# A change to a kernel

A Trainium2 kernel in raw Bass. Each change is traced through the code before it is run; then its result is given, and at the end why.

## The inputs

From the reference program:

~~~python
D_MODEL = 1024
BATCH = 1
SEQ = 256
DEPTH = 1
N_MEM = 256
A_HEADS = 8
A_HEAD_DIM = 64
A_WIDTH = A_HEADS * A_HEAD_DIM
IDX_HEADS = 8
IDX_DIM = 64
TOPK_MAX = 256
Q_BLOCK = 128
CONV_WIDTH = 512
CONV_K = 3
X_HEADS = 4
X_HEAD_DIM = D_MODEL // X_HEADS
D_FF = 2816
ROPE_THETA = 10000.0
EPS = 1e-6
SPLITS = (A_WIDTH, A_HEAD_DIM, A_HEAD_DIM, IDX_HEADS * IDX_DIM, IDX_DIM, IDX_HEADS,
          CONV_WIDTH, CONV_WIDTH, CONV_WIDTH, D_MODEL, D_MODEL)
IN_WIDTH = (A_WIDTH + 2 * A_HEAD_DIM + IDX_HEADS * IDX_DIM + IDX_DIM + IDX_HEADS
            + 3 * CONV_WIDTH + 2 * D_MODEL)
DEPTH_2 = 2
N_A_LAYERS = DEPTH_2 // 2
N_B_LAYERS = DEPTH_2 - N_A_LAYERS
HEAD_DIM = 64
RWKV_HEADS = D_MODEL // HEAD_DIM
D_DECAY_LORA = max(32, int(round(1.8 * D_MODEL ** 0.5 / 32)) * 32)
D_AAA_LORA = max(32, int(round(1.8 * D_MODEL ** 0.5 / 32)) * 32)
D_MV_LORA = max(32, int(round(1.3 * D_MODEL ** 0.5 / 32)) * 32)
GN_EPS = 64e-5
N_Q_HEADS = D_MODEL // HEAD_DIM
def setup_inputs(seed=0):
    out = dict(first_inputs(seed))
    for name, value in second_inputs(seed + 1).items():
        if name != "x":
            out[name + "_2"] = value
    return out
def setup_inputs(seed=0):
    import zlib
    import numpy as np
    out = dict(_drawn_inputs(seed))
    spreads = {}
    factors = {'ffn2_post_g': 3.524,
     'ln_mix_2': 4.888,
     'ln_mlp_2': 3.497,
     'a_w1_2': 8.0,
     'a_w2_2': 8.0,
     'a_a1_2': 4.767,
     'a_a2_2': 4.774,
     'a_gn_g_2': 30.122,
     'a_gn_b_2': 31.937,
     'kv_norm_2': 8.0,
     'k_gain_2': 8.0,
     'b_q_gain_2': 8.0,
     'b_sinks_2': 200.0}
    for name, (base, spread) in spreads.items():
        noise = np.random.default_rng([zlib.crc32(name.encode()), seed]).standard_normal(out[name].shape)
        drawn = base * np.exp(spread * noise) if base else spread * noise
        out[name] = __import__('jax').numpy.asarray(drawn.astype(out[name].dtype))
    for name, factor in factors.items():
        out[name] = (out[name] * factor).astype(out[name].dtype)
    return out
~~~

## The kernel

This version passes the check below. Parts that the changes do not touch are left out, as marked.

~~~python
from contextlib import ExitStack
import numpy as np
import concourse.bass as bass
from concourse import mybir
F32 = mybir.dt.float32
F32R = mybir.dt.float32r
U8 = mybir.dt.uint8
ALU = mybir.AluOpType
ACT = mybir.ActivationFunctionType
AX = mybir.AxisListType.X
P = 128
SEQ = 256
# ... lines 13 to 17 left out
HD = 64
# ... lines 19 to 32 left out
DECAY = float(np.exp(-0.5))
# ... lines 34 to 46 left out
for _n, _w in (("ident", 128), ("cos", 64), ("sin", 64), ("causal", 384), ("invalid", 384), ("dist", 384), ("tri", 129),
               ("ends", 2), ("upper", 512), ("pair", 128), ("ident64", 64)):
# ... lines 49 to 51 left out
LEVELS = 5
HALF = P // 2
def shape_constants():
    c = np.zeros((P, N_CONST), np.float32)
    def put(name, a):
        at, w = CONSTS[name]
        c[:, at:at + w] = a.reshape(P, w)
    i = np.arange(P)
    eye = np.eye(P, dtype=np.float32)
    put("ident", eye)
    inv = np.float32(10000.0) ** (-np.arange(0, HD, 2, dtype=np.float32) / np.float32(HD))
    ang = np.arange(SEQ, dtype=np.float32)[:, None] * inv[None, :]
    put("cos", np.cos(ang).reshape(NT, P, 32).transpose(1, 0, 2).astype(np.float32))
    put("sin", np.sin(ang).reshape(NT, P, 32).transpose(1, 0, 2).astype(np.float32))
    q = np.concatenate([np.repeat(i[:, None], P, 1), np.repeat(i[:, None] + P, SEQ, 1)], 1)
    k = np.concatenate([np.arange(P), np.arange(SEQ)])[None, :]
    put("causal", (k <= q).astype(np.float32))
    put("invalid", np.where(k <= q, 0.0, NONCAUSAL).astype(np.float32))
    dist = q - k
    put("dist", np.where((dist >= 0) & (dist < P), dist, BIG).astype(np.float32))
    s, t = i[:, None], i[None, :]
    before = np.arange(-1, P)[None, :]
# ... lines 74 to 80 stand in the diff
    lev = np.zeros((P, 2, LEVELS + 1, HALF), np.float32)
    for n in range(LEVELS + 1):
        b = 2 ** n
        same = r // (2 * b) == q // (2 * b)
        lev[:, 0, n], lev[:, 1, n] = same & (r // b < q // b), same & (r // b > q // b)
# ... lines 86 to 89 left out
    def one(self, sem=None):
        sem = self.results if sem is None else sem
        if isinstance(sem, Later):
            sem = sem.sem
        self.reached[sem.name] = self.reached.get(sem.name, 0) + 1
        self.last = (sem, self.reached[sem.name])
        return sem, 1
class Later:
    def __init__(self, sem, before):
        self.sem, self.before = sem, before
# ... lines 100 to 107 left out
    def add(self, src, slot=None, parts=None, width=512):
        c = len(self.src)
        slot = self.next if slot is None else slot % SPLIT_SLOTS
# ... lines 111 to 123 left out
def build(nc, a, out):
    with ExitStack() as ctx:
# ... lines 126 to 129 left out
        def sem(name):
            return ctx.enter_context(nc.semaphore(name))
# ... lines 132 to 146 left out
        levels = sb("levels", [P, 2, LEVELS + 1, HALF], U8)
# ... lines 148 to 152 left out
        acc = ps("acc", [P, NT, D])
        gp = ps("gp", [P, NT, 512])
# ... lines 155 to 158 left out
        ident = const("ident")
# ... lines 160 to 186 left out
        def split_hi_one(A, c, loaded, loaded_n, used_n, r, s, parts=None, n=512):
# ... lines 188 to 193 left out
            for n, (j, at, row) in enumerate(parts):
# ... lines 195 to 201 left out
        def split_lo_one(V, c, r, s, parts=None, n=512):
# ... lines 203 to 206 left out
            for n, (j, at, row) in enumerate(parts):
# ... lines 208 to 225 left out
        class Product:
            def __init__(self, w, kts, blocks, gain=None):
                self.blocks, self.kts, self.first = blocks, kts, []
                for c0, n in blocks:
                    self.first.append(len(plan.src))
                    for k in range(0, kts, 2):
                        parts = None if gain is None else [(j, slice(0, n), gain + k + j) for j in range(2)]
# ... lines 233 to 306 left out
        class ToColumns:
            turned, hi, done, done_plain = sem("turned"), sem("cols_hi"), sem("cols_done"), sem("plain_cols_done")
# ... lines 309 to 319 left out
            def pe_token(self, T, t, src, ready):
                T.e.wait_ge(*ready)
                for g in range(2):
# ... lines 323 to 325 left out
                    for k in range(4):
                        mm = T.e.transpose(tp[:, g, k * P:(k + 1) * P], src(t)[:, (4 * g + k) * P:(4 * g + k + 1) * P], ident)
                    mm.then_inc(*T.one(self.turned))
            def act_token(self, A, t, *targets):
                for k in range(self.kts):
                    A.e.wait_ge(self.turned, self.turned0 + 2 * t + k // 4 + 1)
# ... lines 332 to 345 left out
            def pe_wide(self, T, t, g, bank, src, ready):
                T.e.wait_ge(*ready)
                for k in range(4):
                    mm = T.e.transpose(bank[:, k * P:(k + 1) * P], src[:, (4 * g + k) * P:(4 * g + k + 1) * P], ident)
                mm.then_inc(*T.one(self.turned))
            def wide(self, x, t, g):
                return x[:, 4 * g:4 * g + 4, t * P:(t + 1) * P]
            def act_wide(self, A, t, g, bank, x):
                A.e.wait_ge(self.turned, self.turned0 + 2 * t + g + 1)
# ... lines 355 to 363 left out
            def pe_group(self, T, n, src):
                if n >= 2:
                    T.e.wait_ge(*self.done_at(2 * (n - 1)))
                for j in range(2):
                    for t in range(NT):
                        at = (2 * j + t) * P
                        mm = T.e.transpose(tp[:, n % 2, at:at + P], src(2 * n + j, t), ident)
                mm.then_inc(*T.one(self.turned))
# ... lines 372 to 376 left out
            def act_group(self, A, n, x, gain=None):
                A.e.wait_ge(self.turned, self.turned0 + n + 1)
# ... lines 379 to 391 left out
            def act_plain(self, A, x, gain):
                for k in range(self.kts):
                    A.e.wait_ge(self.turned, self.turned0 + k // 2 + 1)
# ... lines 395 to 397 left out
        class PreNorm:
            scaled = sem("norm_scaled")
            def __init__(self, gain, scratch, x, deferred=False, second=None):
                self.rms, self.turn = Rms(), ToColumns(plain=x is None, by_token=deferred, sets=1 if second is None else 2)
                self.gain, self.scratch, self.x, self.deferred = gain, scratch, x, deferred
                self.targets = [(x, gain)] + ([] if second is None else [second])
# ... lines 404 to 486 left out
        class FeedForward:
# ... lines 488 to 569 left out
            def act_middle_token(self, A, i, t):
                if self.gated:
                    A.e.activation(self.silu[:, t, 0:256], gp[:, t, 0:256], ACT.Silu, scale=self.norm.st[:, t:t + 1]).then_inc(self.acted, 1)
                else:
                    A.e.activation(self.silu[:, t, :], gp[:, t, :], ACT.Relu, scale=self.norm.st[:, t:t + 1]).then_inc(self.acted, 1)
# ... lines 575 to 746 left out
            def act_out_token(self, A, t):
                (hi, lo), turned = self.tail_at(t)
                A.e.wait_ge(self.tail_turned, self.tail0 + t + 1)
                A.e.activation(hi, turned, ACT.Copy).then_inc(self.tail_hi, 1)
            def dve_out_token(self, V, t):
                (hi, lo), turned = self.tail_at(t)
                V.e.wait_ge(self.tail_hi, self.tail0 + t + 1)
                V.e.tensor_tensor(lo, turned, hi.bitcast(F32), ALU.subtract).then_inc(self.tail_cols, 1)
# ... lines 755 to 804 left out
        class SetUp:
            def sp(self, sp):
                sp.dma_start(ident, a["consts"][:, 0:P]).then_inc(consts_loaded, 16)
# ... lines 808 to 821 left out
            def sp_rest(self, sp):
                sp.dma_start(consts[:, P:N_CONST], a["consts"][:, P:N_CONST]).then_inc(levels_loaded, 16)
                sp.dma_start(flat(0, 0, 2 * (LEVELS + 1) * HALF), a["levels"]).then_inc(levels_loaded, 16)
            def pe(self, T):
# ... lines 826 to 828 left out
                T.e.transpose(gp[:, 0, 0:n], gain_rows[0][0:n, :], ident[0:n, 0:n]).then_inc(*T.one(gains_turned))
                T.e.transpose(gp[:, 0, n:n + 48], gain_rows[1][0:48, :], ident[0:48, 0:48]).then_inc(*T.one(gains_turned))
            def act(self, A):
                A.e.wait_ge(gains_turned, 2)
                n = GAIN_SPLIT
                A.e.activation(gains[:, 0:n], gp[:, 0, 0:n], ACT.Copy).then_inc(*A.one(gains_ready))
                A.e.activation(gains[:, GAINS["mu"]:GAINS["mu"] + 48], gp[:, 0, n:n + 48], ACT.Copy).then_inc(*A.one(gains_ready))
# ... lines 836 to 839 left out
            def dve_levels(self, V):
                V.e.wait_ge(levels_loaded, 32)
                V.e.tensor_copy(levels[:, :, :, :].rearrange("p a l s -> p (a l s)"), flat(0, 0, 2 * (LEVELS + 1) * HALF)).then_inc(*V.one())
# ... lines 843 to 854 left out
        class Mix:
            BLOCKS = [(512, 512), (1024, 200), (0, 512), (GATE_C, 512), (CONV_IN, 512), (GATE_B, 512),
                      (G_A, 512), (G_A + 512, 512), (G_B, 512), (G_B + 512, 512)]
            def __init__(self):
# ... lines 859 to 868 left out
                self.taken, self.roped, self.turned, self.columns = sem(n + "taken"), sem(n + "roped"), sem(n + "turned"), sem(n + "columns")
# ... lines 870 to 921 left out
            def pe_rows_turn(self, T, bank, slot, at):
# ... lines 923 to 925 left out
                mm.then_inc(*T.one(self.turned))
            def pe_keys_turn(self, T, n, bank, slot, at):
# ... lines 928 to 930 left out
                mm.then_inc(*T.one(self.turned))
# ... lines 932 to 1082 left out
            def act_turned(self, A, n, bank, dst):
                A.e.wait_ge(self.turned, n)
# ... lines 1085 to 1273 left out
            def dve_o_rows(self, V, t):
# ... lines 1275 to 1280 left out
                V.e.tensor_tensor(by_head(self.o_row[t]), by_head(self.side(t)), s.unsqueeze(2).to_broadcast([P, A_HEADS, HD]), ALU.mult).then_inc(*V.one(self.normed))
# ... lines 1282 to 1303 left out
            def dve(self, V):
# ... lines 1305 to 1379 left out
                self.dve_gate_a(V, 1, self.ya1, lambda t: gp[:, t, :])
# ... lines 1381 to 1388 left out
        class MemoryAttention:
            def __init__(self):
# ... lines 1391 to 1398 left out
                self.taken, self.turned, self.columns = Later(mix.taken, 18), Later(mix.turned, 6), Later(mix.columns, 6)
# ... lines 1400 to 1408 left out
            def gp_bank(self, t):
                return gp[:, t, :]
# ... lines 1411 to 1435 left out
            def pe_turn(self, T, n, slot, free):
                T.e.wait_ge(*free)
                for j in range(2):
                    for t in range(NT):
                        k = 2 * (n % 4) + j
                        mm = T.e.transpose(tp[:, n % 2, (2 * j + t) * P:(2 * j + t + 1) * P], rows(slot)[:, t, k * P:(k + 1) * P], ident)
                mm.then_inc(*T.one(self.turned))
            def pe_logits(self, T, n):
                t, g = self.ORDER[n]
                for e in range(2):
                    head = 2 * g + e
                    for j in range(2):
                        mm = T.e.matmul(gp[:, n % 2, e * SEQ:(e + 1) * SEQ], self.q_cols[:, 2 * head + j, t * P:(t + 1) * P],
                                        self.k_cols[:, 2 * head + j, :], start=j == 0, stop=j == 1)
                mm.then_inc(*T.one(self.logit))
            def pe_probs(self, T, head):
# ... lines 1452 to 1454 left out
                for c in range(2):
                    for t in range(NT):
                        mm = T.e.transpose(tp[:, head % 2, (2 * c + t) * P:(2 * c + t + 1) * P], self.probs[:, t, head, c * P:(c + 1) * P], ident)
                mm.then_inc(*T.one(self.p_turned))
            def pe_values(self, T, head):
# ... lines 1460 to 1463 left out
                for j in range(2):
                    for c in range(2):
                        mm = T.e.matmul(gp[:, head % 2, j * SEQ:(j + 1) * SEQ], rows(3)[:, c, head * XHD + j * P:head * XHD + (j + 1) * P],
# ... lines 1467 to 1533 left out
            def act_turn(self, A, n):
                A.e.wait_ge(*stage(self.turned, n + 1))
                x, k = (self.k_cols if n < 4 else self.q_cols), 2 * (n % 4)
                A.e.activation(x[:, k:k + 2, :].rearrange("p k s -> p (k s)"), tp[:, n % 2, :], ACT.Copy).then_inc(*A.one(self.columns))
            def act_exp(self, A, n):
                t, g = self.ORDER[n]
                A.e.wait_ge(*stage(self.maxed, n + 1))
                for e in range(2):
                    head = 2 * g + e
                    at = 4 * t + head
                    A.e.activation(self.probs[:, t, head, :], gp[:, n % 2, e * SEQ:(e + 1) * SEQ], ACT.Exp, scale=XHD ** -0.5,
# ... lines 1545 to 1548 left out
            def act_o(self, A, head):
                A.e.wait_ge(*stage(self.o, head + 1))
                A.e.activation(XA[0][:, 2 * head:2 * head + 2, :].rearrange("p k s -> p (k s)"), gp[:, head % 2, :], ACT.Copy).then_inc(*A.one(self.o_hi))
# ... lines 1552 to 1628 left out
            def dve_max(self, V, n):
# ... lines 1630 to 1632 left out
                V.e.tensor_reduce(m, gp[:, n % 2, :].rearrange("p (h m) -> p h m", h=2), AX, ALU.max, negate=True).then_inc(*V.one())
                V.e.wait_ge(*V.last)
                V.e.tensor_scalar(m, m, XHD ** -0.5, None, ALU.mult).then_inc(*V.one(self.maxed))
            def dve_normed(self, V, n):
# ... lines 1637 to 1641 left out
                V.e.tensor_tensor(p, p, s.unsqueeze(2).to_broadcast([P, 2, SEQ]), ALU.mult).then_inc(*V.one(self.normed))
            def dve_o(self, V, head):
                V.e.wait_ge(*stage(self.o_hi, head + 1))
                at = slice(2 * head, 2 * head + 2)
                hi = XA[0][:, at, :].rearrange("p k s -> p (k s)").bitcast(F32)
                V.e.tensor_tensor(XA[1][:, at, :].rearrange("p k s -> p (k s)"), gp[:, head % 2, :], hi, ALU.subtract).then_inc(*V.one(self.o_done))
# ... lines 1648 to 1692 left out
        class TimeMix:
            R, K, V, W, A, G = range(6)
            GROUPS = R_HEADS // 4
            def __init__(self):
# ... lines 1697 to 1711 left out
                self.prev, self.prev_exp, self.rows_ready, self.turned = sem(n + "prev"), sem(n + "prev_exp"), sem(n + "rows_ready"), sem(n + "turned")
                self.cols, self.pairs, self.masked, self.a_mat = sem(n + "cols"), sem(n + "pairs"), sem(n + "masked"), sem(n + "a_mat")
                self.identity, self.first_x, self.first_y = sem(n + "identity"), sem(n + "first_x"), sem(n + "first_y")
                self.z, self.z_done = [sem(f"{n}z{x}") for x in range(2)], [sem(f"{n}z_done{x}") for x in range(2)]
                self.x, self.x_done = [sem(f"{n}x{x}") for x in range(2)], [sem(f"{n}x_done{x}") for x in range(2)]
                self.inv_y, self.inv_y_done = [sem(f"{n}inv_y{x}") for x in range(2)], [sem(f"{n}inv_y_done{x}") for x in range(2)]
                self.rhs, self.rhs_done, self.u, self.u_done = sem(n + "rhs"), sem(n + "rhs_done"), sem(n + "u"), sem(n + "u_done")
                self.carry, self.carry_done = sem(n + "carry"), sem(n + "carry_done")
                self.y, self.y_done, self.state, self.state_done = sem(n + "y"), sem(n + "y_done"), sem(n + "state"), sem(n + "state_done")
                self.g2_loaded, self.gate, self.centred, self.var = sem(n + "g2_loaded"), sem(n + "gate"), sem(n + "centred"), sem(n + "var")
                self.gn_rstd, self.bonus, self.y_rows, self.squared = sem(n + "gn_rstd"), sem(n + "bonus"), sem(n + "y_rows"), sem(n + "squared")
                self.taken = Later(mix.taken, 30)
                self.h_cols, self.xx, self.xs, self.xs_low = cols(0), cols(1), cols(7), cols(6)
                self.wa = flat(2, 0, 1024).rearrange("p (k n) -> p k n", k=KT)
                self.wa_mu = flat(5, 0, 1024).rearrange("p (k n) -> p k n", k=KT)
# ... lines 1727 to 1741 left out
                self.fm = [[place[:, 1024 * s:1024 * (s + 1)].rearrange("p (j a s) -> p j a s", j=2, a=4) for s in range(2)]
                           for place in (arena[1][:, :], xb[1])]
                self.mt = [place.rearrange("p (m a s) -> p m a s", m=4, a=4) for place in (arena[0][:, :], xb[0])]
                front = mid_f[1]
                self.x_inv = [by_head(flat(3, 0, 256)), by_head(front[:, 0:256])]
                self.y_inv = [by_head(flat(3, 256, 256)), by_head(front[:, 256:512])]
                self.z_buf = [by_head(gain_b[1][:, 512:768]), by_head(front[:, 512:768])]
                self.rhs_buf = [by_head(gain_b[1][:, 0:256]), by_head(flat(3, 1024, 256))]
                self.u_buf = [by_head(gain_b[1][:, 256:512]), by_head(flat(3, 1792, 256))]
# ... lines 1751 to 1802 left out
            def bank(self, q):
                if q == 1:
                    return lambda t: acc[:, t, 0:512]
                return lambda t: (tp if q in (3, 5) else gp)[:, t, :]
# ... lines 1807 to 1810 left out
            def part(self, x, t, g):
# ... lines 1812 to 1814 left out
            def dve_h_cols(self, V, g):
                at = GAINS["ln_mix"] + 4 * g
                V.e.wait_ge(*stage(self.h_turned, g + 1))
                V.e.tensor_tensor(self.part(self.h_cols, 0, g), self.turned_part(g), gains[:, at:at + 4].unsqueeze(2).to_broadcast([P, 4, P]),
# ... lines 1819 to 1826 left out
            def dve_mix_part(self, V, t, g):
                ks, at = slice(4 * g, 4 * g + 4), t * P
# ... lines 1829 to 1840 left out
            def dve_lo_part(self, V, t, g):
                V.e.wait_ge(self.mixed_hi, 2 * t + g + 1)
                V.e.tensor_tensor(self.part(XA[1], t, g), self.part(self.xs, t, g), self.part(XA[0], t, g).bitcast(F32), ALU.subtract).then_inc(*V.one(self.mixed_lo))
            def act_hi_part(self, A, t, g):
                A.e.wait_ge(self.mixed, 2 * t + g + 1)
                A.e.activation(self.part(XA[0], t, g), self.part(self.xs, t, g), ACT.Copy).then_inc(*A.one(self.mixed_hi))
# ... lines 1847 to 1857 left out
            def dve_fold(self, V):
                V.e.wait_ge(self.lora1_loaded, 64)
                for e, n in enumerate((self.W, self.A)):
                    at = GAINS["mu"] + 8 * n
                    V.e.tensor_tensor(self.wa_mu[:, :, 64 * e:64 * e + 64], self.wa[:, :, 64 * e:64 * e + 64],
                                      gains[:, at:at + 8].unsqueeze(2).to_broadcast([P, KT, 64]), ALU.mult).then_inc(*V.one(self.mixed if e else None))
# ... lines 1864 to 1915 left out
            def act_diag(self, A, t):
                A.e.wait_ge(self.pre.rms.ready, NT * self.pre.rms.n + t + 1)
                A.e.activation(self.scaled_ident[:, t, :], ident, ACT.Copy, scale=self.pre.rms.st[:, t:t + 1]).then_inc(*A.one(self.diag))
# ... lines 1919 to 1931 left out
            def pe_r_token(self, T, t, g):
                r = self.prods[0]
                T.e.wait_ge(self.mixed_lo, 2 * t + g + 1)
                for m in range(2 * g, 2 * g + 2):
                    c = r.first[0] + m
                    T.e.wait_ge(lo_done, c + 1)
                    for j in range(2):
                        k = 2 * m + j
                        mm = product(T.e, gp[:, t, :], XA, k, t, plan.split[c], j, 0, 512, k == 0, k == KT - 1)
                    if t == NT - 1:
                        mm.then_inc(chunk_used, 1)
            def pe_wa(self, T):
                T.e.wait_ge(self.lora1_loaded, 64)
                T.e.wait_ge(self.mixed, self.MADE_WA)
                for n, (w, x) in enumerate(((self.wa, self.h_cols), (self.wa_mu, self.xx))):
# ... lines 1947 to 1995 left out
            def pe_rows(self, T):
# ... lines 1997 to 2019 left out
                self.pe_sum(T, 0, lambda b: gp[:, b, :], const("tri")[:, 0:P], self.prev)
# ... lines 2021 to 2023 left out
                self.pe_sum(T, 1, lambda b: gp[:, b, :], const("tri")[:, 0:P], self.prev)
# ... lines 2025 to 2030 left out
            def dve_kk_raw(self, V, b):
# ... lines 2032 to 2034 left out
                V.e.tensor_tensor(self.kk_part(7, b), self.kk_part(5, b), gain_b[1][:, b * 512:(b + 1) * 512].unsqueeze(1).to_broadcast([P, NT, 512]),
# ... lines 2036 to 2042 left out
            def dve_kk_rows(self, V, b):
                V.e.wait_ge(self.kk_rstd, b + 1)
                x = self.by_row_head(self.kk_part(7, b))
                s = self.kk_stat(b).rearrange("p (t h) -> p t h", t=NT).unsqueeze(3).to_broadcast([P, NT, 8, HD])
# ... lines 2047 to 2083 left out
            def pool_rows(self, G):
                for b in range(2):
                    G.e.wait_ge(self.kk_ss, b + 1)
                    s = self.kk_stat(b)
                    G.e.tensor_tensor(s, s, half[:, 0:1].to_broadcast([P, 16]), ALU.pow).then_inc(*G.one(self.kk_rstd))
# ... lines 2089 to 2099 left out
            def act_prev(self, A, t):
                A.e.wait_ge(self.prev, t + 1)
                A.e.activation(rows(0)[:, t, :], gp[:, :, :].rearrange("p b n -> p (b n)"), ACT.Exp).then_inc(*A.one(self.prev_exp))
# ... lines 2103 to 2124 left out
                self.act_decays(A, 1)
                self.take_v_token(A, 0)
                self.act_prev(A, 1)
                A.e.wait_ge(*A.last)
                A.e.activation(self.decay_end, self.decay_end, ACT.Exp).then_inc(*A.one(self.decay_ready))
# ... lines 2130 to 2137 stand in the diff
                at = (4 * g + m) * HD
                return rows(slot)[:, t, at:at + HD]
            def pair_rows(self, slot, t, g, j):
                at = (2 * g + j) * P
                return rows(slot)[:, t, at:at + P]
            def pe_columns(self, T, u):
                s, i, t, g = self.place(u)
                if i:
                    T.e.wait_ge(self.z_done[s], LEVELS * i)
                    T.e.wait_ge(self.rhs_done, u - 1)
                else:
# ... lines 2149 to 2159 stand in the diff
                T.e.wait_ge(self.cols, 2 * (u + 1))
                if i:
                    T.e.wait_ge(self.y_done, u - 1)
                    T.e.wait_ge(self.state_done, min(u - 1, self.GROUPS))
                for j in range(2):
                    for a in range(2):
                        for e in range(2):
                            part = slice(e * HD, (e + 1) * HD)
                            mm = T.e.matmul(self.stream_banks(s)[2 * j + e][:, 256 * a:256 * a + 256], fm[part, j, 2 + a, :],
                                            fm[part, j, 0:2, :].rearrange("p a s -> p (a s)"), start=True, stop=True)
                            if a:
                                mm.then_inc(*T.one(self.pairs))
            def pe_a_mat(self, T, u):
                s, i, t, g = self.place(u)
# ... lines 2174 to 2183 stand in the diff
                s, i, t, g = self.place(u)
                if n == 0:
                    T.e.wait_ge(self.masked, 4 * u + 4)
# ... lines 2187 to 2194 stand in the diff
                if n == 0:
                    T.e.wait_ge(self.first_y, 2 * (u + 1))
# ... lines 2197 to 2208 stand in the diff
                if t:
                    T.e.wait_ge(self.state_done, u - self.GROUPS + 1)
                for j in range(2):
                    if t:
                        T.e.matmul(tp[:, s, j * P:(j + 1) * P], self.fm[i % 2][s][:, j, 0, :], self.s_buf[:, 2 * g + j, :], start=True, stop=True)
                    for m in (2 * j, 2 * j + 1):
                        mm = T.e.matmul(tp[:, s, m * HD:(m + 1) * HD], self.mt[s][:, m, 2, :], self.head_rows(6, t, g, m), start=t == 0, stop=True,
                                        skip_group_check=t > 0)
                mm.then_inc(*T.one(self.rhs))
            def pe_u_first(self, T, u):
                s, i, t, g = self.place(u)
# ... lines 2220 to 2238 stand in the diff
                T.e.wait_ge(self.u_done, 2 * u + 2)
                if t == 0:
                    for j in range(2):
                        dst = acc[:, s, j * P:(j + 1) * P]
                        T.e.matmul(dst, self.pair_rows(5, t, g, j), self.pair_rows(6, t, g, j), start=True, stop=False)
                        mm = T.e.matmul(dst, self.pair_rows(2, t, g, j), self.u_buf[s][:, 2 * j:2 * j + 2, :].rearrange("p m d -> p (m d)"),
                                        start=False, stop=True)
                    mm.then_inc(*T.one(self.state))
                for j in range(2):
                    if t:
                        T.e.matmul(acc[:, s, 512 + j * P:512 + (j + 1) * P], self.fm[i % 2][s][:, j, 1, :], self.s_buf[:, 2 * g + j, :], start=True, stop=True)
                    for m in (2 * j, 2 * j + 1):
                        dst = acc[:, s, 512 + m * HD:512 + (m + 1) * HD]
                        T.e.matmul(dst, self.mt[s][:, m, 3, :], self.head_rows(6, t, g, m), start=t == 0, stop=False, skip_group_check=t > 0)
                        mm = T.e.matmul(dst, self.mt[s][:, m, 1, :], self.u_buf[s][:, m, :], start=False, stop=True, skip_group_check=t > 0)
                mm.then_inc(*T.one(self.y))
            def spare_bank(self, n):
                return gp[:, 0, :] if n == 0 else tp[:, 0, :]
            def late_bank(self, n):
                return gp[:, 1, :] if n == 0 else tp[:, 1, :]
# ... lines 2259 to 2319 left out
            def act_columns(self, A, u):
# ... lines 2321 to 2323 left out
                for j in range(2):
                    A.e.wait_ge(self.turned, 2 * u + j + 1)
                    A.e.activation(self.fm[i % 2][s][:, j].rearrange("p a s -> p (a s)"), self.stream_banks(s)[2 + j], ACT.Copy).then_inc(*A.one(self.cols))
            def act_identity(self, A, u):
# ... lines 2328 to 2330 left out
                for dst in (self.y_inv[s], self.x_inv[s]):
                    A.e.activation(dst, const("ident64").unsqueeze(1).to_broadcast([P, 4, HALF]), ACT.Copy).then_inc(*A.one(self.identity))
            def act_z(self, A, u, n):
                s = u % 2
                A.e.wait_ge(self.z[s], LEVELS * (u // 2) + n + 1)
                A.e.activation(self.z_buf[s].rearrange("p m d -> p (m d)"), gp[:, s, 0:256], ACT.Copy).then_inc(*A.one(self.z_done[s]))
# ... lines 2337 to 2339 left out
            def act_u(self, A, u, c):
                s, at = u % 2, slice(c * HALF, (c + 1) * HALF)
                A.e.wait_ge(self.u, 2 * u + c + 1)
                A.e.activation(self.u_buf[s][at].rearrange("p m d -> p (m d)"), acc[at, s, 0:256], ACT.Copy).then_inc(*A.one(self.u_done))
# ... lines 2344 to 2386 left out
            def four(self, mask):
                return mask.unsqueeze(1).to_broadcast([P, 4, HALF])
            def dve_masks(self, V, u):
                s = u % 2
                for m in range(4):
                    V.e.wait_ge(self.pairs, 4 * u + m + 1)
                    V.e.tensor_tensor(self.mt[s][:, m].rearrange("p a s -> p (a s)"), self.stream_banks(s)[m], const("upper"), ALU.mult).then_inc(*V.one(self.masked))
            def dve_first(self, V, u):
                s = u % 2
                V.e.wait_ge(self.identity, 2 * (u + 1))
                V.e.wait_ge(self.a_mat, u + 1)
                for e in range(2):
# ... lines 2399 to 2408 stand in the diff
                    V.e.wait_ge(self.x[s], (LEVELS - 1) * i + n + 1)
                    V.e.copy_predicated(self.x_inv[s], self.four(levels[:, 1, n + 1, :]),
                                        acc[:, s, 512:768].rearrange("p (m s) -> p m s", m=4)).then_inc(*V.one(self.x_done[s]))
                V.e.wait_ge(self.inv_y[s], LEVELS * i + n + 1)
                V.e.copy_predicated(self.y_inv[s], self.four(levels[:, 0, n + 1, :]),
                                    acc[:, s, 0:256].rearrange("p (m s) -> p m s", m=4)).then_inc(*V.one(self.inv_y_done[s]))
# ... lines 2415 to 2422 stand in the diff
                    V.e.wait_ge(self.state, u + 1)
                    V.e.wait_ge(self.decay_ready, 1)
                    for j in range(2):
                        c = 2 * g + j
                        V.e.scalar_tensor_tensor(self.s_buf[:, c, :], acc[:, s, j * P:(j + 1) * P], self.decay_end[:, c:c + 1], const("pair"),
# ... lines 2428 to 2528 left out
            def gn_stat(self, s, n, by_head=False):
                t, h0, h1 = self.PARTS[n]
                s = s[:, 16 * t + h0:16 * t + h1]
                return s.unsqueeze(2).to_broadcast([P, h1 - h0, HD]) if by_head else s
            def act_gn(self, A, n):
                A.e.wait_ge(self.centred, n + 1)
                if n:
                    A.e.wait_ge(self.turned, 2 * self.UNITS)
# ... lines 2537 to 2566 left out
            def dve_bonus(self, V, t):
                hd = lambda x: x.rearrange("p (h d) -> p h d", d=HD)
                if t:
                    V.e.wait_ge(self.turned, 2 * self.UNITS)
                else:
                    V.e.wait_ge(self.y_done, self.GROUPS)
                w = self.bonus_w[:, 16 * t:16 * t + 16].unsqueeze(2).to_broadcast([P, 16, HD])
# ... lines 2574 to 2588 left out
            def pool_gn(self, G, n):
# ... lines 2590 to 2592 left out
                G.e.tensor_tensor(s, s, half[:, 0:1].to_broadcast([P, h1 - h0]), ALU.pow).then_inc(*G.one(self.gn_rstd))
# ... lines 2594 to 2610 left out
        class WindowAttention:
# ... lines 2612 to 2616 left out
            def __init__(self):
# ... lines 2618 to 2623 left out
                for m in range(2):
                    plan.add(self.kv_src(m), parts=[(j, slice(256 * i, 256 * i + 256), self.GKV + 4 * m + 2 * j + i) for j in range(2) for i in range(2)])
# ... lines 2626 to 2657 left out
            def add_q(self, b):
                for m in range(KT // 2):
                    plan.add(two_rows(a["b_wq_2"][0], 2 * m, 512 * b, 512), parts=[(j, slice(0, 512), self.GN + 2 * m + j) for j in range(2)])
# ... lines 2661 to 2676 left out
            def bank(self, n):
                return (gp[:, 0, :], gp[:, 1, :], tp[:, 0, :], tp[:, 1, :])[n]
            def q_bank(self, u):
                return acc[:, u % 2, (u // 2) * 512:(u // 2 + 1) * 512]
            def entry_bank(self, t, g):
                return tp[:, g, :] if t == 0 else gp[:, g, :]
# ... lines 2683 to 2696 left out
            def pool(self, G):
                self.rms.pool(G)
                for n, s in ((1, self.ss_q[:, 0:8]), (2, self.ss_q[:, 8:16]), (3, self.ss_k), (4, self.ss_q[:, 16:24]), (5, self.ss_q[:, 24:32])):
                    G.e.wait_ge(self.ss, n)
                    G.e.tensor_tensor(s, s, half[:, 0:1].to_broadcast([P, s.shape[1]]), ALU.pow).then_inc(*G.one(self.rstd))
# ... lines 2702 to 2714 left out
            def pe_kv(self, T, t):
                for m in range(2):
                    c = self.kv_first + m
                    T.e.wait_ge(lo_done, c + 1)
                    for j in range(2):
                        for i in range(2):
                            k = 4 * m + 2 * j + i
                            mm = product(T.e, gp[:, t, 0:256], XA, k, t, plan.split[c], j, 256 * i, 256, k == 0, k == KT - 1)
                    if t == NT - 1:
                        mm.then_inc(chunk_used, 1)
            def pe_turn_q(self, T, u, free):
                T.e.wait_ge(*stage(*free))
                T.e.wait_ge(self.q_rows, u + 1)
                for k in range(4):
                    mm = T.e.transpose(self.turn_bank(u)[:, k * P:(k + 1) * P], self.q_row[u % 2][:, k * P:(k + 1) * P], ident)
                mm.then_inc(*T.one(self.q_turned))
            def pe_logits(self, T, u, frees):
# ... lines 2732 to 2734 left out
                for i, heads in enumerate(self.PAIRS):
                    T.e.wait_ge(*stage(*frees[i]))
                    for j, head in enumerate(heads):
                        part = slice((head % 2) * HD, (head % 2 + 1) * HD)
                        mm = T.e.matmul(self.logit_bank(u, i)[:, j * keys:(j + 1) * keys], self.q_cols[u][part, head // 2, :],
                                        self.k_cols[part, kv, 0:keys], start=True, stop=True)
                    mm.then_inc(*T.one(self.logit))
            def pe_turn_p(self, T, u, frees):
                for n, (g, c) in enumerate(self.p_groups(u)):
                    T.e.wait_ge(*stage(self.exped, 9 * u + 4 * (g + 1)))
                    T.e.wait_ge(*stage(*frees[n]))
                    for j in range(4):
                        mm = T.e.transpose(self.p_bank(u, n)[:, j * P:(j + 1) * P], self.logits[u][:, 4 * g + j, c * P:(c + 1) * P], ident)
# ... lines 2748 to 2829 left out
            def act_take_kv(self, A):
                A.e.wait_ge(chunk_used, self.kv_first + 2)
                for t in range(NT):
                    A.e.activation(self.kv_rows[:, t, :], gp[:, t, 0:256], ACT.Copy, scale=self.rstd_at(t)).then_inc(*A.one(self.kv_taken))
# ... lines 2834 to 2902 left out
            def dve_q_rows(self, V, u):
# ... lines 2904 to 2906 left out
                V.e.scalar_tensor_tensor(self.by_head(self.q_row[u % 2]), self.by_head(self.q_bank(u)), self.rstd_at(u % 2),
                                         self.ss_q[:, 8 * u:8 * u + 8].unsqueeze(2).to_broadcast([P, 8, HD]), ALU.mult, ALU.mult).then_inc(*V.one(self.q_rows))
# ... lines 2909 to 2916 left out
            def dve_k_rows(self, V):
                V.e.wait_ge(self.rstd, self.SS_K)
                for t in range(NT):
                    k = self.by_head(self.kv_rows[:, t, 0:P])
                    V.e.wait_ge(*V.last)
                    V.e.tensor_tensor(k, k, self.ss_k[:, 2 * t:2 * t + 2].unsqueeze(2).to_broadcast([P, 2, HD]), ALU.mult).then_inc(*V.one())
                    V.e.wait_ge(*V.last)
                    for c in range(2):
                        V.e.tensor_tensor(self.k_twice[:, t, :, c, :], k, self.k_gain.unsqueeze(1).to_broadcast([P, 2, HD]), ALU.mult).then_inc(*V.one(self.k_rows if c else None))
# ... lines 2926 to 3135 left out
def kernel(**inputs):
# ... lines 3137 to 3139 left out
    consts, levels = shape_constants()
# ... lines 3141 to 3147 left out
~~~

## The check

Each version is built for the chip and then run in the instruction-level simulator with its race detector on. The run must end, and the outputs must be finite and agree with the reference within bounds. A version can fail by a data race, a semaphore race, a deadlock, NaN or inf, wrong values, a read of memory that it has not written, or a refusal by the build. The simulator fills memory that was never written with NaN and refuses most reads of bytes that still belong to an earlier tile.

## Change 1, to the kernel above

~~~diff
--- before.py
+++ after.py
@@ -74,7 +74,8 @@
     put("tri", -DECAY * ((s <= before).astype(np.float32) - (s < P // 2).astype(np.float32)))
     put("ends", -DECAY * np.stack([(i >= P // 2), (i < P // 2)], 1).astype(np.float32))
     strict, full = (s < t).astype(np.float32), (s <= t).astype(np.float32)
-    put("upper", np.stack([strict, full, strict, full], 1).astype(np.float32))
+    turned = np.roll(strict, HALF, 1)
+    put("upper", np.stack([turned, full, turned, full], 1).astype(np.float32))
     put("pair", (s // HALF == t // HALF).astype(np.float32))
     r, q = (i % HALF)[:, None], np.arange(HALF)[None, :]
     put("ident64", (r == q).astype(np.float32))
@@ -2130,8 +2131,9 @@
             UNITS = 2 * GROUPS
             def place(self, u):
                 return u % 2, u // 2, u // self.GROUPS, u % self.GROUPS
-            def halves(self):
-                return [(m, slice(c * HALF, (c + 1) * HALF)) for m in range(4) for c in range(2)]
+            def crossed(self):
+                first, second = slice(0, HALF), slice(HALF, P)
+                return (first, second), (second, first)
             def stream_banks(self, s):
                 return acc[:, s, 0:512], acc[:, s, 512:1024], gp[:, s, :], tp[:, s, :]
             def head_rows(self, slot, t, g, m):
@@ -2149,11 +2151,14 @@
                     T.e.wait_ge(self.prev_exp, NT)
                     T.e.wait_ge(*stage(self.taken, 11 + s))
                 T.e.wait_ge(self.rows_ready, t + 1)
+                def half_turn(j, at, there):
+                    return T.e.transpose(self.stream_banks(s)[2 + j][:, there], self.pair_rows(7, t, g, j)[at, :], ident[at, at])
                 for j in range(2):
-                    bank = self.stream_banks(s)[2 + j]
-                    for n, slot in enumerate((7, 4, 2, 5)):
-                        mm = T.e.transpose(bank[:, n * P:(n + 1) * P], self.pair_rows(slot, t, g, j), ident)
-                    mm.then_inc(*T.one(self.turned))
+                    half_turn(j, *self.crossed()[j])
+                for j in range(2):
+                    for n, slot in enumerate((4, 2, 5), 1):
+                        T.e.transpose(self.stream_banks(s)[2 + j][:, n * P:(n + 1) * P], self.pair_rows(slot, t, g, j), ident)
+                    half_turn(j, *self.crossed()[1 - j]).then_inc(*T.one(self.turned))
             def pe_pairs(self, T, u):
                 s, i, t, g = self.place(u)
                 fm = self.fm[i % 2][s]
@@ -2174,10 +2179,10 @@
                 fm = self.fm[i % 2][s]
                 T.e.wait_ge(self.masked, 4 * u + 2)
                 for j in range(2):
-                    for c in range(2):
+                    for at, there in self.crossed():
                         for e in range(2):
-                            part, at = slice(e * HD, (e + 1) * HD), slice(c * HALF, (c + 1) * HALF)
-                            mm = T.e.matmul(acc[at, s, e * 512 + j * HALF:e * 512 + (j + 1) * HALF], fm[part, j, 0, at], fm[part, j, 2, at],
+                            part = slice(e * HD, (e + 1) * HD)
+                            mm = T.e.matmul(acc[at, s, e * 512 + j * HALF:e * 512 + (j + 1) * HALF], fm[part, j, 0, there], fm[part, j, 2, at],
                                             start=True, stop=True)
                 mm.then_inc(*T.one(self.a_mat))
             def pe_z(self, T, u, n):
@@ -2187,8 +2192,9 @@
                     T.e.wait_ge(self.first_x, 2 * (u + 1))
                 else:
                     T.e.wait_ge(self.x_done[s], (LEVELS - 1) * i + n)
-                for m, at in self.halves():
-                    mm = T.e.matmul(gp[at, s, m * HALF:(m + 1) * HALF], self.mt[s][at, m, 0, at], self.x_inv[s][at, m, :], start=True, stop=True)
+                for m in range(4):
+                    for at, there in self.crossed():
+                        mm = T.e.matmul(gp[there, s, m * HALF:(m + 1) * HALF], self.mt[s][at, m, 0, there], self.x_inv[s][at, m, :], start=True, stop=True)
                 mm.then_inc(*T.one(self.z[s]))
             def pe_xy(self, T, u, n):
                 s, i, t, g = self.place(u)
@@ -2197,12 +2203,15 @@
                 else:
                     T.e.wait_ge(self.inv_y_done[s], LEVELS * i + n)
                 T.e.wait_ge(self.z_done[s], LEVELS * i + n + 1)
-                if n < LEVELS - 1:
-                    for m, at in self.halves():
-                        mm = T.e.matmul(acc[at, s, 512 + m * HALF:512 + (m + 1) * HALF], self.y_inv[s][at, m, :], self.z_buf[s][at, m, :], start=True, stop=True)
-                    mm.then_inc(*T.one(self.x[s]))
-                for m, at in self.halves():
-                    mm = T.e.matmul(acc[at, s, m * HALF:(m + 1) * HALF], self.z_buf[s][at, m, :], self.y_inv[s][at, m, :], start=True, stop=True)
+                for m in range(4):
+                    at_m = slice(m * HALF, (m + 1) * HALF)
+                    if n < LEVELS - 1:
+                        for at, there in self.crossed():
+                            mm = T.e.matmul(acc[at, s, 512:1024][:, at_m], self.y_inv[s][there, m, :], self.z_buf[s][there, m, :], start=True, stop=True)
+                        if m == 3:
+                            mm.then_inc(*T.one(self.x[s]))
+                    for at, there in self.crossed():
+                        mm = T.e.matmul(acc[there, s, 0:512][:, at_m], self.z_buf[s][there, m, :], self.y_inv[s][there, m, :], start=True, stop=True)
                 mm.then_inc(*T.one(self.inv_y[s]))
             def pe_rhs(self, T, u):
                 s, i, t, g = self.place(u)
@@ -2220,19 +2229,19 @@
                 T.e.wait_ge(self.inv_y_done[s], LEVELS * (i + 1))
                 T.e.wait_ge(self.rhs_done, u + 1)
                 for m in range(4):
-                    mm = T.e.matmul(acc[0:HALF, s, m * HD:(m + 1) * HD], self.y_inv[s][0:HALF, m, :], self.rhs_buf[s][0:HALF, m, :], start=True, stop=True)
+                    mm = T.e.matmul(acc[0:HALF, s, m * HD:(m + 1) * HD], self.y_inv[s][HALF:P, m, :], self.rhs_buf[s][HALF:P, m, :], start=True, stop=True)
                 mm.then_inc(*T.one(self.u))
             def pe_carry(self, T, u):
                 s = u % 2
                 T.e.wait_ge(self.u_done, 2 * u + 1)
                 for m in range(4):
-                    mm = T.e.matmul(acc[HALF:P, s, 512 + m * HD:512 + (m + 1) * HD], self.mt[s][0:HALF, m, 0, HALF:P], self.u_buf[s][0:HALF, m, :], start=True, stop=True)
+                    mm = T.e.matmul(acc[0:HALF, s, 512 + m * HD:512 + (m + 1) * HD], self.mt[s][0:HALF, m, 0, 0:HALF], self.u_buf[s][0:HALF, m, :], start=True, stop=True)
                 mm.then_inc(*T.one(self.carry))
             def pe_u_second(self, T, u):
                 s = u % 2
                 T.e.wait_ge(self.carry_done, u + 1)
                 for m in range(4):
-                    mm = T.e.matmul(acc[HALF:P, s, m * HD:(m + 1) * HD], self.y_inv[s][HALF:P, m, :], self.rhs_buf[s][HALF:P, m, :], start=True, stop=True)
+                    mm = T.e.matmul(acc[HALF:P, s, m * HD:(m + 1) * HD], self.y_inv[s][0:HALF, m, :], self.rhs_buf[s][0:HALF, m, :], start=True, stop=True)
                 mm.then_inc(*T.one(self.u))
             def pe_y(self, T, u):
                 s, i, t, g = self.place(u)
@@ -2399,10 +2408,9 @@
                     src = acc[:, s, e * 512:e * 512 + 2 * HALF].rearrange("p (j d) -> p j d", j=2)
                     V.e.copy_predicated(self.x_inv[s][:, e::2, :], levels[:, 1, 0, :].unsqueeze(1).to_broadcast([P, 2, HALF]), src).then_inc(*V.one(self.first_x))
                 V.e.wait_ge(self.masked, 4 * u + 4)
-                for c in range(2):
-                    at = slice(c * HALF, (c + 1) * HALF)
-                    V.e.copy_predicated(self.y_inv[s][at], levels[at, 0, 0, :].unsqueeze(1).to_broadcast([HALF, 4, HALF]),
-                                        self.mt[s][at, :, 0, at]).then_inc(*V.one(self.first_y))
+                for at, there in self.crossed():
+                    V.e.copy_predicated(self.y_inv[s][there], levels[at, 0, 0, :].unsqueeze(1).to_broadcast([HALF, 4, HALF]),
+                                        self.mt[s][at, :, 0, there]).then_inc(*V.one(self.first_y))
             def dve_xy(self, V, u, n):
                 s, i = u % 2, u // 2
                 if n < LEVELS - 1:
@@ -2415,8 +2423,8 @@
             def dve_carry(self, V, u):
                 s = u % 2
                 V.e.wait_ge(self.carry, u + 1)
-                r = self.rhs_buf[s][HALF:P].rearrange("p m d -> p (m d)")
-                V.e.tensor_tensor(r, r, acc[HALF:P, s, 512:768], ALU.add).then_inc(*V.one(self.carry_done))
+                r = self.rhs_buf[s][0:HALF].rearrange("p m d -> p (m d)")
+                V.e.tensor_tensor(r, r, acc[0:HALF, s, 512:768], ALU.add).then_inc(*V.one(self.carry_done))
             def dve_state(self, V, u):
                 s, i, t, g = self.place(u)
                 if t == 0:
~~~

### Trace

1. The hunks, in order.
- `shape_constants`: quarters 0 and 2 of `upper` become `np.roll(strict, HALF, 1)`; width stays 4 × 128 = 512.
- `halves` goes; `crossed` gives (0:64, 64:128) and (64:128, 0:64).
- `pe_columns`: slot 7 is transposed in two half transposes per bank (`gp[:, s]`, `tp[:, s]`); `turned` still counts once per j.
- `pe_a_mat`: the stationary columns become `there`.
- `pe_z`: output partitions of `gp` become `there`.
- `pe_xy`: x and y matmuls interleave per m, in `acc[:, s]` banks 1 and 0.
- `pe_u_first`, `pe_carry`, `pe_u_second`: halves of `y_inv`, `rhs_buf`, `mt` and `acc` swap.
- `dve_first`: the `y_inv` write goes to the other half.
- `dve_carry`: partitions 0:64 of `rhs_buf` and `acc`.

2. Layout from `pe_columns`. For j=0, `half_turn(0, first, second)` puts rows 0:64 into `gp` columns 64:128; later `half_turn(0, second, first)` puts rows 64:128 into columns 0:64. For j=1 the order is second to first, then first to second, in `tp`. Both banks get all of columns 0:128, so `fm[:, j, 0, c]` holds time (c+64) mod 128. Slots 4, 2, 5 land at 128, 256, 384, as before. No column is left unwritten for `act_columns`, which reads the whole bank.

3. Operand legality of a half transpose: input [64, 128], `ident[at, at]` is a 64 × 64 diagonal block and hence an identity, output [128, 64]. For `at` = 64:128, both SBUF operands start at partition 64 and the output at 0. The Trainium skill's TensorE page ties the row tile to the operands' start at 0/32/64/96, which 64 satisfies.

4. Could half transposes on different row tiles collide in one bank? The Trainium skill's PSUM page says two row tiles writing one bank × quadrant collide. Order for s=0: rows 0:64 to `gp`; rows 64:128 to `tp`; three full transposes to `gp`; rows 64:128 to `gp`; three full to `tp`; rows 0:64 to `tp`. The adjacent pair of halves at the start uses two banks. In each bank the two halves are separated by full 128-row transposes, which share rows with both. The following `pe_pairs` work is behind `cols`. No pair of distinct half tiles meets in one bank.

5. Semaphore order there: `half_turn(j, *self.crossed()[1 - j]).then_inc(*T.one(self.turned))` is the last write into bank j. `act_columns` waits 2u+j+1. While ACT reads `gp` after the first increment, PE writes only `tp`; the early j=1 half went to `tp` and is counted by the second increment. The entry waits (`z_done`, `rhs_done`, `rows_ready`) stand ahead of both banks' first writes. For u=2, `rhs_done` ≥ 1 covers unit 0; for u=15, ≥ 14 covers unit 13, the same stream.

6. Mask. `pe_pairs` multiplies `fm[.., 2+a, :]` by `fm[.., 0:2, :]`: quarters are (2,0), (2,1), (3,0), (3,1). Those with fm 0 have turned columns: quarters 0 and 2. `turned[:, c] = strict[:, (c-64) mod 128]`, and (c-64) mod 128 is the time in column c. The mask matches. Quarters 1 and 3 stay natural, and `pe_y` uses just those plus fm 1.

7. `pe_a_mat`: `fm[part, j, 0, there]` is time `at`, moving operand is time `at`, output partitions `at`. Row tile e writes bank e, so two row tiles never share a bank. `first_x` reads the natural layout, unchanged.

8. `dve_first`: `mt[at, :, 0, there]` has rows of time `at` and columns of time `at`, the diagonal block, shape [64, 4, 64]. It goes to `y_inv[there]`, with mask `levels[at, 0, 0, :]`. Masks are built from `i % HALF`, so both halves are alike. Is the operand set legal? Mask and source start in the same partition, so they are not two SBUF inputs in different quadrants; only the output differs, and the Trainium skill's VectorE page makes a changed output quadrant a held start, not a hang. Increments stay two, matching `first_y` ≥ 2(u+1).

9. `pe_z`: lhsT `mt[at, m, 0, there]`, rhs `x_inv[at]`, contraction time `at`, output `gp[there]`. `z_buf` is therefore turned. Row tile 0 always writes partitions 64:128, row tile 64 always 0:64: one bank, but different quadrants for every m. No shared bank × quadrant.

10. `pe_xy`, x part: `y_inv[there]`, `z_buf[there]` are both time `at`; output `acc[at, s, 512:1024]`, natural, as `x_inv` needs. y part: same operands, output `acc[there, s, 0:512]`, turned, as `y_inv` needs. For m=0: rows 64 to quadrants 0–1 of bank 1, rows 0 to quadrants 2–3 of bank 1, rows 64 to 2–3 of bank 0, rows 0 to 0–1 of bank 0. m=1 and m=3 repeat it at columns +64 and +192. Again no row-tile clash.

11. Is `x` raised too soon? It sits on the last x matmul, m=3; four m's are written by then, and the TensorE page says matmuls complete in program order. What follows is two y matmuls into bank 0, reading `z_buf` and `y_inv`. DVE, after `x`, reads bank 1 and writes `x_inv`. The `y_inv` copy waits for `inv_y`, on the final y matmul. For n=4 no x matmul runs and no DVE x wait exists. Counts: four x and five y per unit, the same as `(LEVELS - 1) * i` and `LEVELS * i`.

12. `pe_rhs`: lhsT are fm 0 and `mt[.., 2, :]`, both turned; both products write turned rows, so addition agrees. Time 0:64 sits in partitions 64:128 of `rhs_buf`. The copying function is not printed; it keeps its earlier layout provided that it copies partition for partition.

13. `pe_u_first`: `y_inv[HALF:P]` and `rhs_buf[HALF:P]`, time first, to `acc[0:HALF]`. `act_u` with c=0 makes `u_buf[0:64]` natural. `pe_carry`: rows time first, `mt` columns 0:64 = time second, output `acc[0:HALF, s, 512:768]`, and `dve_carry` adds to `rhs_buf[0:HALF]`, which is time second. `pe_u_second` uses partitions 0:64 into `acc[HALF:P]`, natural again. `pe_y` and the state then see natural `u_buf`.

14. Hazards of that tail: carry waits `u_done` ≥ 2u+1, so bank 0's ACT read is over; bank 1's x values were copied before `inv_y_done` reached 5(i+1). `u_second` waits `carry_done` ≥ u+1. `dve_carry` writes 0:64 after `u_first`, which read 64:128. No unordered pair appears. `carry`'s `start=True` covers its quadrants, and each product is a single closed group.

15. Omitted lines might still call `halves`, or use fm 0 or quarter 0 in the old layout; nothing printed does so. The waits in `act_identity` are not printed, but `y_inv` as a whole is still read under the same semaphores.

16. Forecast: no fault found. The riskiest new access is the split transpose of two row tiles into one bank, closed by the full transposes between `half_turn(j, *self.crossed()[j])` and the final half. The next is the cross-half `copy_predicated`, whose two SBUF inputs share `at`. The time permutation is consistent from `upper` to `u_buf`, so a pass is expected.

Verdict before the run: it passes the check (chance of passing: 88 in 100).

### Result

The version failed with a data race.

~~~text
PsumBankConflict: PSUM bank conflict (core 0): PE WRITE(gp) and the earlier PE WRITE(gp) both use PSUM bank 4, partitions 0-31, and nothing orders them: the earlier instruction is PE instruction #3375 and engine PE is only synchronized with PE instructions through #3374. PSUM collision: two Tensor Engine matmuls from different row tiles (stationary operands at SBUF partitions 0 and 64, tiling mode 64x128) write the same PSUM bank quadrant (partitions 0-127 and 0-127) without ordering. The PE array runs different row tiles of one tiling mode concurrently; on trn2 this is NRT error 1004 (PSUM_COLLISION) at 4 or more fp32 columns per matmul and silently wrong sums at 1-2 columns.
Prior Instruction I-7982 :  PE Matmult wait:S[rwkv_rows_ready]>=1 out=[dt.float32@gp_set+64:[[1024, 128], [1, 64]]] in=[dt.float32@sb_consts_set:[[2243, 64], [1, 64]], dt.float32@sb_arena7_set:[[2048, 64], [1, 128]]] start_tensor_calc=True stop_tensor_calc=True is_transpose=True tile_size=(64, 128) tile_position=(0, 0) 
Current Instruction I-7987 :  PE Matmult out=[dt.float32@gp_set:[[1024, 128], [1, 64]]] in=[dt.float32@sb_consts_set+143616:[[2243, 64], [1, 64]], dt.float32@sb_arena7_set+131072:[[2048, 64], [1, 128]]] start_tensor_calc=True stop_tensor_calc=True is_transpose=True tile_size=(64, 128) tile_position=(64, 0)  update:S[rwkv_turned]++1
~~~

## Trying a fix

The message names two `half_turn` transposes in `gp`, bank 4. I-7982, PE #3375, reads rows 0:64 and writes columns 64:128; I-7987 reads rows 64:128 and writes columns 0:64. Between them stand the `tp` half (I-7983) and three full transposes into `gp` (I-7984 to I-7986), with no wait. PE is synchronized only through #3374, so queue order leaves row tiles 0 and 64 unordered on partitions 0-127; the full transposes, which step 4 trusted, do not order them. The return line of `half_turn` set this off. In `tp` the same slip stands, rows 64:128 first. A repair can order the halves or remove the row tiles. Contracting all 128 rows against 64 identity columns yields the same turned columns without another semaphore.

~~~diff
--- before.py
+++ after.py
@@ -2153,5 +2153,5 @@
                 T.e.wait_ge(self.rows_ready, t + 1)
                 def half_turn(j, at, there):
-                    return T.e.transpose(self.stream_banks(s)[2 + j][:, there], self.pair_rows(7, t, g, j)[at, :], ident[at, at])
+                    return T.e.matmul(self.stream_banks(s)[2 + j][:, there], self.pair_rows(7, t, g, j), ident[:, at], start=True, stop=True)
                 for j in range(2):
                     half_turn(j, *self.crossed()[j])
~~~

Both writes in each bank now use all 128 rows, so no pair of row tiles remains in `pe_columns`. Output column c still holds time (c+64) mod 128, and the `turned` counts stay. The new risk is arithmetic: a product with identity columns replaces a transpose, and needs finite rows and adequate fp32 precision. Later row-tile changes in one bank quadrant pass through `cols`, `masked` or `inv_y_done`. The unprinted copy into `rhs_buf` remains the main uncertainty. Chance of passing: 86 in 100.

The patched version passed the check.

The patched version passed; it was not run on a chip. The patch cures the fault in both `gp` and `tp`: full-row products leave no row tiles to order, and the turned layout stays. It gives up the half transposes. "Later row-tile changes in one bank quadrant pass through `cols`, `masked` or `inv_y_done`" is too short a list: `pe_a_mat` to `pe_xy` passes through `first_x`. The copy into `rhs_buf` was a guess at left-out lines.

## Why change 1 failed

The deciding rule is in the message and the Trainium skill's PSUM page: different row tiles of one tiling mode must not write one bank and quadrant at once, and software must order them. Disjoint columns do not help. Before the change, each transpose here used all rows with the whole `ident`, so no row tiles met.

Chip harm is unclear: the pages report collisions between row tiles, yet say matmuls complete in program order, and do not settle whether full-row transposes between keep the halves apart (not run).

The trace in hindsight. Step 4 asked the right question, listed the order correctly, and closed it falsely: "No pair of distinct half tiles meets in one bank." Both halves write each bank over all 128 partitions, and the full transposes between them are not a wait. The PSUM page it had just cited asks for software synchronization. Step 16 then leaned on the same closing, calling the split transpose the riskiest access yet taking it as closed.

The comparison that would have shown it is with `pe_z`: step 9 cleared that one rightly because its two row tiles write different partition halves. In `half_turn` the output slice is `[:, there]`, all 128 partitions, so no such separation exists.

Step 5 has a smaller slip that does not bear on the failure: it checks `rhs_done` at u=15, which does not exist. A width of 1024 with heads of 64 gives 16 heads, so `GROUPS = R_HEADS // 4` is 4, `UNITS = 2 * GROUPS` is 8, and u ends at 7, where the wait is for 6 and covers unit 5.

The layout tracing in steps 2, 6 and 7 to 13 agrees with the printed lines, and the patched version keeps that layout.

To carry over. When PE matmuls or transposes from different row tiles of one tiling mode write the same PSUM bank and quadrant, in the same columns or not, look between the two writes for an explicit drain or for a semaphore wait that is met only once the first has finished; other PE matmuls or transposes standing between them do not count as one for the checker.
